# Two-layer trunk with convolution, gating, attention, dense and expert feed-forward

A Trainium2 kernel in raw Bass, and a series of changes to it. Each change is traced through the code, then its result is given.

Each layer's `mix` walks 72 weight units: the sync engine loads a unit into `raw`, ACT writes its `whi` part, the vector engine writes the `wlo` remainder, and PE forms each product from three matmuls. ACT and the vector engine prepare units `AHEAD` = 5 ahead of the one PE consumes. Attention is threaded through the same unit numbers: head hd has slot `SLOT_OF_HEAD[hd]`, and its scores, softmax, transpose and output matmuls sit at fixed offsets from that slot. `bank[7]` collects two heads at a time, the even one in partitions 0–63 and the odd one in 64–127, before ACT copies it to `attn_hi` and the vector engine writes the remainder to `attn_lo`. Counting semaphores such as `o_made`, `o_hi` and `o_lo` order the engines.

## The inputs

The reference program's inputs, by name, type and shape:

~~~text
x: float32 [1, 256, 1024]
mix_norm_g: float32 [2, 1024]
w_in: float32 [2, 1024, 6656]
b_gate: float32 [2, 3072]
conv_dw_w: float32 [2, 31, 512]
conv_dw_b: float32 [2, 512]
conv_ln_g: float32 [2, 512]
conv_ln_b: float32 [2, 512]
conv_out_w: float32 [2, 512, 1024]
sgu_ln_g: float32 [2, 512]
sgu_ln_b: float32 [2, 512]
sgu_ws: float32 [2, 4, 128, 128]
sgu_bs: float32 [2, 4, 128]
sgu_out_w: float32 [2, 512, 1024]
attn_rel_bias: float32 [2, 8, 192]
attn_out_w: float32 [2, 512, 1024]
w_out: float32 [2, 1024, 1024]
ffn_norm_g: float32 [2, 1024]
ffn_w_gate: float32 [1, 1024, 2816]
ffn_w_up: float32 [1, 1024, 2816]
ffn_w_down: float32 [1, 2816, 1024]
moe_router: float32 [1, 1024, 8]
moe_w_gate: float32 [1, 8, 1024, 3584]
moe_w_up: float32 [1, 8, 1024, 3584]
moe_w_down: float32 [1, 8, 3584, 1024]
final_norm_g: float32 [1024]
~~~

## The kernel

This version passes the check below. Parts that the changes do not touch are left out, as marked.

~~~python
from contextlib import ExitStack
import concourse.bass as bass
from concourse import mybir
F32 = mybir.dt.float32
F32R = mybir.dt.float32r
I32 = mybir.dt.int32
U32 = mybir.dt.uint32
ACT = mybir.ActivationFunctionType
ALU = mybir.AluOpType
AX = mybir.AxisListType
P = 128
D, T, L = 1024, 256, 2
KD, NT = D // P, T // P
CW, TAPS, CG = 512, 31, 4
HEADS, HD = 8, 64
CHUNK, N_REL = 64, 192
FT = 2816 // P
NE, FE = 8, 3584
NJ = FE // 512
EPS = 1e-6
NEG = -1e30
RSQRT_SEED = float(0x5F3759DF)
UNIT = 1024
RAW, SPLIT, AHEAD = 12, 6, 5
MIX_UNITS, FFN_UNITS, MOE_UNITS = 72, 3 * FT, 12 * NJ
MIX_A, FFN_A = 44, 2 * FT
MIX_BASE = [0, MIX_UNITS + FFN_UNITS]
FFN_BASE = MIX_UNITS
MOE_BASE = MIX_BASE[1] + MIX_UNITS
A_BASE = [0, MIX_A + FFN_A]
FFN_A_BASE = MIX_A
MOE_A_USES = (A_BASE[1] + MIX_A) // 2
Y_USES = 9
BRANCH_UNIT = [28, 40, 52]
BRANCH_GATE = [8, 0, 16]
SLOT_OF_HEAD = [28 + 2 * h for h in range(HEADS)]
C_MIXG, C_GATEB, C_CONVW, C_CONVB, C_LNG, C_LNB, C_FFNG = 0, 8, 32, 156, 160, 164, 168
C_LAYER = 176
def at(constant, turn, stride):
    return constant if turn is None else turn * stride + constant
class Order:
    def __init__(self, eng, sem):
        self.eng, self.sem, self.n, self.turn, self.stride = eng, sem, 0, None, 0
    def value(self, back=0):
        return at(self.n - back, self.turn, self.stride)
    def mark(self, ins):
        ins.then_inc(self.sem, 1)
        self.n += 1
    def link(self, ins):
        self.mark(ins)
        self.eng.wait_ge(self.sem, self.value())
    def enter(self, turn, stride):
        self.turn, self.stride, self.at_entry = turn, stride, self.n
    def leave(self, turns):
        assert self.n - self.at_entry == self.stride, (self.n - self.at_entry, self.stride)
        self.n = self.at_entry + self.stride * turns
        self.turn, self.stride = None, 0
def trunk(nc, x, w_in, conv_out_w, sgu_out_w, attn_out_w, w_out, ffn_w_gate, ffn_w_up, ffn_w_down,
          moe_router, moe_w_gate, moe_w_up, moe_w_down, params, sgu_ln_g, sgu_ln_b, sgu_wsT, sgu_bs,
          rel_reversed, ffn_norm_g, final_norm_g, out):
    with ExitStack() as ctx:
        def sb(name, shape, dt=F32):
            return ctx.enter_context(nc.sbuf_tensor(name, shape, dt))
        def sem(name):
            return ctx.enter_context(nc.semaphore(name))
# ... lines 66 to 74 left out
        def quarter(a, n, k):
            return a[:, n * 1024:(n + 1) * 1024].rearrange("p (k t) -> p k t", k=k)
# ... lines 77 to 110 left out
        S = probs[:, 0:768].rearrange("p (b n) -> p b n", b=2)
# ... lines 112 to 132 left out
        ones1 = v_att[:, 0, 256:384]
        iota = v_att[:, 1, 0:128]
        top = sb("top", [P, NT, 8])
        topi = sb("topi", [P, NT, 8], U32)
        logit = sb("logit", [P, NT, 8])
        flag = sb("flag", [P, 1], I32)
        extv = wsT[0:HEADS, :, :].rearrange("p a b -> p (a b)")
        iota_i = v_att[:, 1, 128:256].bitcast(I32)
        chosen = sb("chosen", [P, NT, NE + 1])
        rank = sb("rank", [P, NT, NE + 1])
# ... lines 143 to 145 left out
        scratch = nc.dram_tensor("rel_rows", (L, HEADS, 384), F32).ap()
        bank = [ctx.enter_context(nc.psum_tensor(f"bank{n}", [P, 512], F32)) for n in range(8)]
# ... lines 148 to 165 left out
        vn_ready, mix_made, um_ready, um_hi, um_lo = (
            sem("vn_ready"), sem("mix_made"), sem("um_ready"), sem("um_hi"), sem("um_lo"))
        s_made, s_read, s_max, s_exp, p_ready, pt_made, pt_read, o_made, o_hi, o_lo = (
            sem("s_made"), sem("s_read"), sem("s_max"), sem("s_exp"), sem("p_ready"),
            sem("pt_made"), sem("pt_read"), sem("o_made"), sem("o_hi"), sem("o_lo"))
        mrg_ready, mrg_hi_s, mrg_lo_s = sem("mrg_ready"), sem("mrg_hi"), sem("mrg_lo")
        fh_hi_s, fh_lo_s = sem("fh_hi"), sem("fh_lo")
# ... lines 173 to 175 left out
            sem("router_in"), sem("route_const"), sem("logits_made"), sem("gap_ready"), sem("gap_exp"),
            sem("chosen_ready"), sem("rank_made"), sem("flag_ready"))
        pick_ready, gathered, slots_a, slots_v = (
            sem("pick_ready"), sem("gathered"), sem("slots_a"), sem("slots_v"))
        pickT_made, pickT_read = sem("pickT_made"), sem("pickT_read")
        eh_made, eh_hi_s, eh_lo_s = sem("eh_made"), sem("eh_hi"), sem("eh_lo")
        ye_hi_s, ye_lo_s, spread, spread_read = (
            sem("ye_hi"), sem("ye_lo"), sem("spread"), sem("spread_read"))
        last_spread, last_spread_read = sem("last_spread"), sem("last_spread_read")
        final_step, out_ready, out_stored = sem("final_step"), sem("out_ready"), sem("out_stored")
        act_step, dve_step, pool_step = sem("act_step"), sem("dve_step"), sem("pool_step")
        block = ctx.enter_context(nc.Block())
        def pcol(layer, c, n=1, half=False):
            a = layer * C_LAYER + c
            return (par_half if half else par)[:, a:a + n]
        @block.sync
        def _(sp):
            def load(u, view, src, turn=None):
                if u >= RAW:
                    sp.wait_ge(lo_made, at(u - RAW + 1, turn, 12))
                dst = raw[:, u % RAW, :]
                if view > 1:
                    dst = dst.rearrange("p (k n) -> p k n", k=view)
                sp.dma_start(dst, src).then_inc(raw_loaded[u % RAW], 16)
            for i in range(NT):
                sp.dma_start(h[:, i, :], x[0, i * P:(i + 1) * P, :]).then_inc(x_loaded[i], 16)
            def load_mix(layer):
                base = MIX_BASE[layer]
                w = w_in[layer].rearrange("(k p) n -> p k n", p=P)
                u = base
                def columns(c):
                    nonlocal u
                    load(u, KD, w[:, :, c:c + P])
                    u += 1
                def rows(c):
                    nonlocal u
                    for k in range(0, KD, 2):
                        load(u, 2, w[:, k:k + 2, c:c + 512])
                        u += 1
# ... lines 215 to 237 left out
            wd = ffn_w_down[0].rearrange("(f p) n -> f p n", p=P)
            def load_ffn(f, turn=None, down=True):
                u = FFN_BASE + (2 + 3 * (f - 1) if f else 0)
                c = at(f * P, turn, 4 * P)
                load(u, KD, wg[:, :, bass.ds(c, P)], turn)
                load(u + 1, KD, wu[:, :, bass.ds(c, P)], turn)
                if down:
                    src = wd[bass.ds(at(f - 1, turn, 4), 1)].rearrange("a p n -> (a p) n")
                    load(u + 2, 1, src, turn)
# ... lines 247 to 251 left out
                def one(view, src):
                    nonlocal u
                    sp.wait_ge(lo_made, at(u - RAW + 1, e, MOE_UNITS))
                    dst = raw[:, u % RAW, :]
                    sp.dma_start(dst.rearrange("p (k n) -> p k n", k=view), src).then_inc(raw_loaded[u % RAW], 16)
                    u += 1
                def down(j):
                    for k in range(4):
                        one(1, dn[:, 4 * j + k:4 * j + k + 1, :])
# ... lines 261 to 277 left out
            def no_units(rnd):
                for u in range(MOE_BASE + MOE_UNITS * NE * rnd, MOE_BASE + MOE_UNITS * NE * rnd + AHEAD):
                    sp.wait_ge(lo_made, u - RAW + 1)
                    sp.dma_start(raw[0:1, u % RAW, 0:P], params[0:1, 0:P]).then_inc(raw_loaded[u % RAW], 16)
# ... lines 282 to 295 left out
        def _(act):
            order = Order(act, act_step)
            def split_hi(u, turn=None, stride=12):
                act.wait_ge(raw_loaded[u % RAW], at(16 * (u // RAW + 1), turn, 16 * stride // RAW))
                if u >= SPLIT or turn is not None:
                    act.wait_ge(unit_used, at(u - SPLIT + 1, turn, stride))
                act.activation(whi[:, u % SPLIT, :], raw[:, u % RAW, :], ACT.Copy).then_inc(hi_made, 1)
            def norm_sums(n):
                for i in range(NT):
                    if n == 0:
                        act.wait_ge(x_loaded[i], 16)
                    else:
                        act.wait_ge(h_ready, 2 * (n - 1) + i + 1)
                    act.activation(xn_tok[:, i, :], h[:, i, :], ACT.Square,
                                   accum_out=small[:, i:i + 1]).then_inc(sumsq, 1)
            def norm_hi(n, gain):
                for k in range(KD):
                    act.wait_ge(xt_made, 4 * n + k // 2 + 1)
                    act.activation(xT_hi[:, k, :], bank[4 + k // 2][:, (k % 2) * T:(k % 2 + 1) * T],
                                   ACT.Copy, scale=gain[:, k:k + 1]).then_inc(xt_hi, 1)
            def mix(layer):
                base, heads, y0 = MIX_BASE[layer], HEADS * layer, Y_USES * layer
                uses0 = A_BASE[layer] // 2
                def used(u):
                    act.wait_ge(unit_used, base + u + 1)
# ... lines 321 to 330 left out
                for u in range(MIX_UNITS):
                    split_hi(base + u + AHEAD)
                    while u >= 8 and taps_done < min(TAPS, 2 + (u - 8) * 4 // 3):
                        tap(taps_done)
                        taps_done += 1
                    if u < 8 and u % 2 == 0:
                        c = u // 2
                        if c >= 2:
# ... lines 339 to 349 left out
                    elif 16 <= u < 24:
                        used(u)
                        dst = (qT if u < 20 else kT)[:, u % 4, :]
                        act.activation(dst, bank[u % 2][:, 0:T], ACT.Copy).then_inc(a_read[u % 2], 1)
                    elif u == 27:
                        used(u)
                        for i in range(NT):
                            act.activation(v_att[:, i, :], bank[2 + i][:, :], ACT.Copy).then_inc(y_read[i], 1)
                    if 20 <= u < 24:
                        act.wait_ge(bias_turned, 4 * layer + u - 19)
                        act.activation(bias_t[:, 2 * (u - 20):2 * (u - 20) + 2, :],
                                       bank[4 + u % 2][:, :].rearrange("p (a t) -> p a t", a=2),
                                       ACT.Copy).then_inc(bias_read, 1)
                    if u == 19:
                        act.wait_ge(um_ready, layer + 1)
                        act.activation(sgu_hi, um, ACT.Copy).then_inc(um_hi, 1)
                    for b in range(3):
                        g = u - BRANCH_UNIT[b]
                        if 0 <= g < 12 and g % 3 < 2:
                            m, yi = 2 * (g // 3) + g % 3, 4 * b + g // 3
                            parity = m % 2
# ... lines 371 to 373 left out
                            act.activation(gate_t[:, yi % 2, m % 2, :], bank[parity][:, 0:T], ACT.Tanh,
                                           scale=0.5, bias=pcol(layer, C_GATEB + BRANCH_GATE[b] + m, half=True))\
                               .then_inc(a_read[parity], 1)
                    for hd in range(HEADS):
                        s = SLOT_OF_HEAD[hd]
                        if u == s:
                            act.wait_ge(s_max, heads + hd + 1)
                            for q, (a, b) in enumerate(((0, 256), (256, 384))):
                                act.activation(S[:, hd % 2, a:b], S[:, hd % 2, a:b], ACT.Exp,
                                               bias=small[:, 8 + 2 * (hd % 2) + q:9 + 2 * (hd % 2) + q],
                                               accum_out=small[:, 12 + 2 * (hd % 2) + q:13 + 2 * (hd % 2) + q])\
                                   .then_inc(s_exp, 1)
                        if u == s + 3:
                            act.wait_ge(pt_made, heads + hd + 1)
                            if hd >= 2:
                                act.wait_ge(o_made, heads + hd - 1)
                            act.activation(pT[:, hd % 2, :], bank[6][:, 0:384], ACT.Copy).then_inc(pt_read, 1)
                        if u == s + 5 and hd % 2:
                            act.wait_ge(o_made, heads + hd + 1)
                            act.activation(attn_hi[:, hd // 2, :], bank[7][:, 0:T], ACT.Copy).then_inc(o_hi, 1)
                    if u == 33:
                        act.wait_ge(centred, layer + 1)
                        act.activation(csq, cacc[:, :, :], ACT.Square).then_inc(squared, 1)
                    if u == 37:
                        act.wait_ge(conv_norm, layer + 1)
                        for c in range(CG):
                            order.mark(act.activation(csq[:, c, :], cacc[:, c, :], ACT.Tanh,
                                                      scale=pcol(layer, C_LNG + c, half=True),
                                                      bias=pcol(layer, C_LNB + c, half=True)))
                    if u == 38:
                        act.wait_ge(act_step, order.value())
                        for c in range(CG):
                            act.activation(cacc[:, c, :], cacc[:, c, :], ACT.Identity,
                                           scale=pcol(layer, C_LNG + c), bias=pcol(layer, C_LNB + c))\
                               .then_inc(conv_act, 1)
                    if u == 40:
                        act.wait_ge(conv_y, layer + 1)
                        act.activation(conv_hi, cacc[:, :, :], ACT.Copy, scale=0.5).then_inc(conv_hi_s, 1)
                    if u >= BRANCH_UNIT[2] and (u - BRANCH_UNIT[2]) % 3 == 2 and u < 64:
                        pair = (u - BRANCH_UNIT[2]) // 3
                        act.wait_ge(mrg_ready, 4 * layer + pair + 1)
                        act.activation(mrg_hi[:, 2 * pair:2 * pair + 2, :], merged[:, 2 * pair:2 * pair + 2, :],
                                       ACT.Copy, scale=0.5).then_inc(mrg_hi_s, 1)
            def ffn_silu(f, turn=None):
                u = FFN_BASE + (2 + 3 * (f - 1) if f else 0)
                act.wait_ge(unit_used, at(u + 1, turn, 12))
                if f >= 2 or turn is not None:
                    act.wait_ge(a_read[1], at(FFN_A_BASE // 2 + f - 1, turn, 4))
                act.activation(f_sl[:, f % 2, :], bank[0][:, 0:T], ACT.Silu).then_inc(a_read[0], 1)
            def ffn_hi(f, turn=None):
                act.wait_ge(a_read[1], at(FFN_A_BASE // 2 + f + 1, turn, 4))
                if f >= 2 or turn is not None:
                    act.wait_ge(unit_used, at(FFN_BASE + 2 + 3 * (f - 2) + 3, turn, 12))
                act.activation(fh_hi[:, f % 2, :], f_h[:, f % 2, :], ACT.Copy).then_inc(fh_hi_s, 1)
            def ffn_step(f, turn=None):
                u = FFN_BASE + 2 + 3 * (f - 1)
                split_hi(u + AHEAD, turn)
                split_hi(u + 1 + AHEAD, turn)
                ffn_silu(f, turn)
                split_hi(u + 2 + AHEAD, turn)
                ffn_hi(f, turn)
            def expert(rnd, e):
                u0 = MOE_BASE + MOE_UNITS * NE * rnd
                for k in range(MOE_UNITS):
                    split_hi(u0 + k + AHEAD, e, MOE_UNITS)
                    j, q = (0, k) if k < 8 else ((k - 8) // 12 + 1, (k - 8) % 12)
                    if j < NJ and q == 1 and j:
                        expert_hi(rnd, e, j - 1)
                    if j < NJ and q == 3:
                        c = NJ * (NE * rnd) + j
                        act.wait_ge(unit_used, at(u0 + k + 1, e, MOE_UNITS))
                        act.wait_ge(a_read[1], at(MOE_A_USES + c, e, NJ))
                        act.activation(e_sl, bank[0][:, :], ACT.Silu).then_inc(a_read[0], 1)
                    if j == 1 and q == 8:
                        act.wait_ge(pickT_made, at(NE * rnd + 1, e, 1))
                        act.activation(pickT, bank[7][:, 0:T], ACT.Copy).then_inc(pickT_read, 1)
                    if j == NJ - 1 and q == 7:
                        gather_read(9 * rnd + 1, e, (0,))
# ... lines 452 to 454 left out
                for n in range(2):
                    act.activation(ye_hi[:, n * 512:(n + 1) * 512], bank[4 + n][:, :], ACT.Copy).then_inc(ye_hi_s, 1)
            def expert_hi(rnd, e, j):
                act.wait_ge(eh_made, at(NJ * NE * rnd + j + 1, e, NJ))
                act.activation(eh_hi, bank[2][:, :], ACT.Copy).then_inc(eh_hi_s, 1)
            def gather_read(n, e=None, rounds=(0, 2)):
                for r in rounds:
                    act.wait_ge(gathered, at(4 * n + r + 1, e, 4))
                    act.activation(slot_parts[r // 2][:, 0:4, :], bank[3][:, :], ACT.Copy).then_inc(slots_a, 1)
            norm_sums(0)
            for u in range(AHEAD):
# ... lines 466 to 485 left out
            for i in range(NT):
                act.wait_ge(xg_ready, i + 1)
                act.activation(tok_hi[:, i, :], xn_tok[:, i, :], ACT.Copy).then_inc(tok_hi_s, 1)
            for k in range(4):
                act.wait_ge(xt_made, 4 * 3 + k + 1)
                act.activation(routeT[:, 2 * k:2 * k + 2, :], bank[4 + k][:, :].rearrange("p (a t) -> p a t", a=2),
                               ACT.Copy).then_inc(route_read, 1)
            act.wait_ge(gap_ready, 2)
            act.activation(small[:, 24:26], small[:, 20:22], ACT.Exp).then_inc(gap_exp, 1)
# ... lines 495 to 508 left out
        def _(dve):
            order = Order(dve, dve_step)
            def split_lo(u, turn=None, stride=12):
                dve.wait_ge(hi_made, at(u + 1, turn, stride))
                dve.tensor_tensor(wlo[:, u % SPLIT, :], raw[:, u % RAW, :], whi[:, u % SPLIT, :],
                                  ALU.subtract).then_inc(lo_made, 1)
            def newton(v, y, t):
                order.link(dve.tensor_tensor(t, y, y, ALU.mult))
                order.link(dve.scalar_tensor_tensor(t, t, -0.5, v, ALU.mult, ALU.mult))
                order.link(dve.scalar_tensor_tensor(y, t, 1.5, y, ALU.add, ALU.mult))
# ... lines 519 to 561 left out
            def norm_lo(n, gain):
                for k in range(KD):
                    dve.wait_ge(xt_hi, 8 * n + 2 * (k // 2) + 2)
                    dve.scalar_tensor_tensor(xT_lo[:, k, :], bank[4 + k // 2][:, (k % 2) * T:(k % 2 + 1) * T],
                                             gain[:, k:k + 1], xT_hi[:, k, :], ALU.mult, ALU.subtract)\
                       .then_inc(xt_lo, 1)
# ... lines 568 to 580 left out
            def mix(layer):
                base, heads, y0 = MIX_BASE[layer], HEADS * layer, Y_USES * layer
                uses0 = A_BASE[layer] // 2
                def used(u):
                    dve.wait_ge(unit_used, base + u + 1)
# ... lines 586 to 601 left out
                for u in range(MIX_UNITS):
# ... lines 603 to 642 left out
                    for hd in range(HEADS):
                        s, two, par2 = SLOT_OF_HEAD[hd], hd % 2, 2 * (hd % 2)
                        if u == s:
                            dve.wait_ge(s_made, heads + hd + 1)
                            dve.wait_ge(bias_read, 4 * (layer + 1))
                            if hd >= 2:
                                dve.wait_ge(pt_made, heads + hd - 1)
                            order.mark(dve.scalar_tensor_tensor(S[:, two, 0:256], bank[4][:, 0:256], HD ** -0.5,
                                                                bias_t[:, hd, :], ALU.mult, ALU.add))
                            dve.scalar_tensor_tensor(S[:, two, 256:384], bank[4][:, 256:384], HD ** -0.5,
                                                     bias_t[:, hd, P:], ALU.mult, ALU.add).then_inc(s_read, 1)
                            dve.wait_ge(s_read, heads + hd + 1)
                            for q, (a, b) in enumerate(((0, 256), (256, 384))):
                                ins = dve.tensor_reduce(small[:, 8 + par2 + q:9 + par2 + q], S[:, two, a:b],
                                                        AX.X, ALU.max, negate=True)
                                if q:
                                    ins.then_inc(s_max, 1)
                                else:
                                    order.mark(ins)
                        if u == s + 1:
                            dve.wait_ge(s_exp, 2 * (heads + hd + 1))
                            order.link(dve.reciprocal(small[:, 16 + par2:18 + par2], small[:, 12 + par2:14 + par2]))
                            for q, (a, b) in enumerate(((0, 256), (256, 384))):
                                dve.tensor_scalar(S[:, two, a:b], S[:, two, a:b],
                                                  small[:, 16 + par2 + q:17 + par2 + q], None, ALU.mult)\
                                   .then_inc(p_ready, 1)
                        if u == s + 5 and two:
                            dve.wait_ge(o_hi, (heads + hd + 1) // 2)
                            dve.tensor_tensor(attn_lo[:, hd // 2, :], bank[7][:, 0:T], attn_hi[:, hd // 2, :],
                                              ALU.subtract).then_inc(o_lo, 1)
                    if u == 32:
                        dve.wait_ge(mean_made, layer + 1)
                        dve.tensor_tensor(cacc[:, :, :], cacc[:, :, :],
                                          bank[5][:, 0:T].unsqueeze(1).to_broadcast([P, CG, T]),
                                          ALU.subtract).then_inc(centred, 1)
                    if u == 34:
                        dve.wait_ge(var_made, layer + 1)
                        v_st, y_st, t_st = stat[:, 0, :], stat[:, 1, :], stat[:, 2, :]
                        order.link(dve.tensor_scalar(v_st, bank[5][:, T:2 * T], EPS, None, ALU.add))
                        order.link(dve.tensor_scalar(y_st.bitcast(I32), v_st.bitcast(I32), -0.5, RSQRT_SEED,
                                                     ALU.mult, ALU.add))
                        newton(v_st, y_st, t_st)
                    if u == 36:
                        newton(v_st, y_st, t_st)
                        newton(v_st, y_st, t_st)
                        dve.tensor_tensor(cacc[:, :, :], cacc[:, :, :],
                                          stat[:, 1:2, :].to_broadcast([P, CG, T]), ALU.mult).then_inc(conv_norm, 1)
                    if u == 39:
                        dve.wait_ge(conv_act, CG * (layer + 1))
                        dve.scalar_tensor_tensor(cacc[:, :, :], csq, 1.0, cacc[:, :, :], ALU.add, ALU.mult)\
                           .then_inc(conv_y, 1)
                    if u == 40:
                        dve.wait_ge(conv_hi_s, layer + 1)
                        dve.scalar_tensor_tensor(conv_lo, cacc[:, :, :], 0.5, conv_hi, ALU.mult, ALU.subtract)\
                           .then_inc(conv_lo_s, 1)
                    for b in range(3):
                        g = u - BRANCH_UNIT[b]
                        if 0 <= g < 12 and g % 3 == 2:
                            pair, yi = g // 3, 4 * b + g // 3
                            a_uses = uses0 + 10 + 4 * b + pair + 1
                            dve.wait_ge(a_read[0], a_uses)
                            dve.wait_ge(a_read[1], a_uses)
                            used(u)
                            y = bank[2 + yi % 2][:, :].rearrange("p (m t) -> p m t", m=2)
                            dst = merged[:, 2 * pair:2 * pair + 2, :]
                            tmp = dst if b == 0 else mtmp
                            if b == 2 and pair:
                                dve.wait_ge(mrg_ready, 4 * layer + pair)
                            dve.scalar_tensor_tensor(tmp, gate_t[:, yi % 2, :, :], 1.0, y, ALU.add, ALU.mult)\
                               .then_inc(y_read[yi % 2], 1)
                            if b:
# ... lines 714 to 717 left out
                                else:
                                    order.link(ins)
                    if u >= BRANCH_UNIT[2] + 3 and (u - BRANCH_UNIT[2]) % 3 == 0 and u <= 64:
                        pair = (u - BRANCH_UNIT[2]) // 3 - 1
                        merged_lo(layer, pair)
                add_to_h(2 * layer, base + MIX_UNITS - 1)
            def merged_lo(layer, pair):
                dve.wait_ge(mrg_hi_s, 4 * layer + pair + 1)
                dve.scalar_tensor_tensor(mrg_lo[:, 2 * pair:2 * pair + 2, :], merged[:, 2 * pair:2 * pair + 2, :],
                                         0.5, mrg_hi[:, 2 * pair:2 * pair + 2, :], ALU.mult, ALU.subtract)\
                   .then_inc(mrg_lo_s, 1)
            def ffn_mul(f, turn=None):
                u = FFN_BASE + (2 + 3 * (f - 1) if f else 0) + 1
                dve.wait_ge(unit_used, at(u + 1, turn, 12))
                dve.wait_ge(a_read[0], at(FFN_A_BASE // 2 + f + 1, turn, 4))
                dve.tensor_tensor(f_h[:, f % 2, :], f_sl[:, f % 2, :], bank[1][:, 0:T], ALU.mult)\
                   .then_inc(a_read[1], 1)
            def ffn_lo(f, turn=None):
                dve.wait_ge(fh_hi_s, at(f + 1, turn, 4))
                dve.tensor_tensor(fh_lo[:, f % 2, :], f_h[:, f % 2, :], fh_hi[:, f % 2, :], ALU.subtract)\
                   .then_inc(fh_lo_s, 1)
            def ffn_step(f, turn=None):
                u = FFN_BASE + 2 + 3 * (f - 1)
                split_lo(u + AHEAD, turn)
                split_lo(u + 1 + AHEAD, turn)
                ffn_mul(f, turn)
                split_lo(u + 2 + AHEAD, turn)
                ffn_lo(f, turn)
            def build_pick(n, e=None):
                if e is not None:
                    dve.wait_ge(pickT_made, at(n - n // 9, e, 1))
                elif n == 0:
                    dve.wait_ge(pickT_read, 1)
                for i in range(NT):
                    c = bass.ds(at(0 if e is None else 1, e, 1), 1)
                    ins = dve.tensor_scalar(pick[:, i, :], iota, slot[:, i, c], chosen[:, i, c],
                                            ALU.is_equal, ALU.mult)
                    ins.then_inc(pick_ready, 1)
            def gather_read(n, e=None, rounds=(1, 3)):
                for r in rounds:
                    dve.wait_ge(gathered, at(4 * n + r + 1, e, 4))
                    dve.tensor_copy(slot_parts[r // 2][:, 4:8, :],
                                    bank[6][:, :].rearrange("p (k s) -> p k s", k=4)).then_inc(slots_v, 1)
            def expert_lo(rnd, e, j):
                dve.wait_ge(eh_hi_s, at(NJ * NE * rnd + j + 1, e, NJ))
                dve.tensor_tensor(eh_lo, bank[2][:, :].rearrange("p (k s) -> p k s", k=4), eh_hi,
                                  ALU.subtract).then_inc(eh_lo_s, 1)
            def spread_add(n, q, e):
                i, half = divmod(q, 2)
                dve.wait_ge(spread, at(4 * n + q + 1, e, 4))
                part = h[:, i, half * 512:(half + 1) * 512]
                c = bass.ds(at(0, e, 1), 1)
                dve.scalar_tensor_tensor(part, bank[6 + q % 2][:, :], weight[:, i, c], part,
                                         ALU.mult, ALU.add).then_inc(spread_read, 1)
            def expert(rnd, e):
                u0 = MOE_BASE + MOE_UNITS * NE * rnd
                for k in range(MOE_UNITS):
                    split_lo(u0 + k + AHEAD, e, MOE_UNITS)
                    j, q = (0, k) if k < 8 else ((k - 8) // 12 + 1, (k - 8) % 12)
                    if j == 0 and q in (4, 5):
                        spread_add(NE * rnd, q - 4, e)
                    if j == 1 and q in (0, 1):
                        spread_add(NE * rnd, q + 2, e)
                    if 0 < j < NJ and q == 2:
                        expert_lo(rnd, e, j - 1)
                    if j < NJ and q == 7:
                        c = NJ * NE * rnd + j
                        dve.wait_ge(unit_used, at(u0 + k + 1, e, MOE_UNITS))
                        dve.wait_ge(a_read[0], at(MOE_A_USES + c + 1, e, NJ))
                        dve.tensor_tensor(e_h, e_sl, bank[1][:, :], ALU.mult).then_inc(a_read[1], 1)
                    if j == 2 and q == 0:
                        build_pick(9 * rnd + 1, e)
                    if j == NJ - 1 and q == 7:
                        gather_read(9 * rnd + 1, e, (1,))
                        expert_lo(rnd, e, NJ - 1)
# ... lines 793 to 857 left out
            def experts(rnd):
                order.link(dve.tensor_scalar(slot[:, :, :], rank[:, :, :], float(-P * rnd), None, ALU.add))
                build_pick(9 * rnd)
                gather_read(9 * rnd)
                with dve.Fori(0, NE) as e:
                    expert(rnd, e)
# ... lines 864 to 882 left out
        def _(pe):
            def unit(u, view, turn=None, stride=12):
                pe.wait_ge(lo_made, at(u + 1, turn, stride))
                return [w[:, u % SPLIT, :].rearrange("p (k n) -> p k n", k=view) for w in (whi, wlo)]
            def product(out_ap, a, b, first, last):
                pe.matmul(out_ap, a[0], b[0], start=first, stop=False)
                pe.matmul(out_ap, a[0], b[1], start=False, stop=False)
                return pe.matmul(out_ap, a[1], b[0], start=False, stop=last)
            def turned(out_ap, w, c, rhs, k_tiles):
                for k in range(k_tiles):
                    ins = product(out_ap, [w[0][:, k, c:c + P], w[1][:, k, c:c + P]],
                                  [rhs[0][:, k, :], rhs[1][:, k, :]], k == 0, k == k_tiles - 1)
                return ins
# ... lines 896 to 906 left out
            def mix(layer):
# ... lines 908 to 912 left out
                def a_unit(u):
                    nonlocal a_index
                    b = a_index % 2
                    w = unit(base + u, KD)
                    if uses0 + a_index // 2:
                        pe.wait_ge(a_read[b], uses0 + a_index // 2)
                    if a_index == 0:
                        for k in range(KD):
                            pe.wait_ge(xt_lo, 8 * norm + k + 1)
                            ins = product(bank[b][:, 0:T], [w[0][:, k, :], w[1][:, k, :]],
                                          [xT_hi[:, k, :], xT_lo[:, k, :]], k == 0, k == KD - 1)
                    else:
                        ins = turned(bank[b][:, 0:T], w, 0, xs, KD)
                    ins.then_inc(unit_used, 1)
                    a_index += 1
# ... lines 928 to 941 left out
                def y_unit(u, b, pair):
                    yi = 4 * b + pair
                    w = unit(base + u, 4)
                    pe.wait_ge([um_lo, conv_lo_s, o_lo][b], [layer + 1, layer + 1, 4 * layer + 4][b])
                    pe.wait_ge(y_read[yi % 2], y0 + 3 + yi // 2)
                    for m in range(2):
                        ins = turned(bank[2 + yi % 2][:, m * T:(m + 1) * T], w, m * P, branch_parts[b], 4)
                    ins.then_inc(unit_used, 1)
                def sgu_mix():
# ... lines 951 to 954 left out
                    for g in range(4):
                        for n in range(NT):
                            c = (g % 2) * T + n * P
                            ins = pe.matmul(bank[2 + g // 2][:, c:c + P], v_tok[:, n, g * P:(g + 1) * P],
                                            wsT[:, g, :], start=True, stop=True)
                    ins.then_inc(mix_made, 1)
                def scores(hd):
                    r, i = slice(64 * (hd % 2), 64 * (hd % 2) + 64), hd // 2
                    if hd == 0:
                        pe.wait_ge(bias_read, 4 * (layer + 1))
                        pe.wait_ge(a_read[0], uses0 + 10)
                        pe.wait_ge(a_read[1], uses0 + 10)
                    if heads + hd:
                        pe.wait_ge(s_read, heads + hd)
                    pe.matmul(bank[4][:, 0:256], qT[r, i, P:T], kT[r, i, :], start=True, stop=True)
                    pe.matmul(bank[4][:, 256:384], qT[r, i, 0:P], kT[r, i, 0:P], start=True, stop=True)\
                      .then_inc(s_made, 1)
                def turn_p(hd):
                    pe.wait_ge(p_ready, 2 * (heads + hd + 1))
                    if heads + hd:
                        pe.wait_ge(pt_read, heads + hd)
                    for n, c in enumerate((256, 0, 128)):
                        ins = pe.transpose(bank[6][:, n * P:(n + 1) * P], S[:, hd % 2, c:c + P], ident[:, :])
                    ins.then_inc(pt_made, 1)
                def head_out(hd):
                    r = slice(64 * (hd % 2), 64 * (hd % 2) + 64)
                    pe.wait_ge(pt_read, heads + hd + 1)
                    pe.wait_ge(y_read[1], y0 + 3)
                    if heads + hd > 1:
                        pe.wait_ge(o_lo, (heads + hd) // 2)
                    c = slice(hd * HD, (hd + 1) * HD)
                    pe.matmul(bank[7][r, 0:T], v_att[:, 0, c], pT[:, hd % 2, 0:T], start=True, stop=False)
                    pe.matmul(bank[7][r, P:T], v_att[:, 1, c], pT[:, hd % 2, T:384], start=False, stop=True)\
                      .then_inc(o_made, 1)
                def channel_mean(src, c0):
                    for c in range(CG):
                        ins = pe.matmul(bank[5][:, c0:c0 + T], ones[:, :], src[:, c, :], start=c == 0, stop=c == 3)
                    return ins
                def turn_bias(r):
                    pe.wait_ge(bias_ready, layer + 1)
                    if r >= 2:
                        pe.wait_ge(bias_read, 4 * layer + r - 1)
                    pe.matmul(bank[4 + r % 2][:, :], anti[:, :], bias_t[:, 2 * r:2 * r + 2, :],
                              start=True, stop=True).then_inc(bias_turned, 1)
                def extras(u):
                    if u == 18:
                        sgu_mix()
                    if 20 <= u < 24:
                        turn_bias(u - 20)
                    if u == 32:
                        pe.wait_ge(conv_v, 2 * (layer + 1))
                        pe.wait_ge(conv_p, 2 * (layer + 1))
                        channel_mean(cacc, 0).then_inc(mean_made, 1)
                    if u == 34:
                        pe.wait_ge(squared, layer + 1)
                        channel_mean(csq, T).then_inc(var_made, 1)
                    for hd in range(HEADS):
                        if u == SLOT_OF_HEAD[hd]:
                            scores(hd)
                        if u == SLOT_OF_HEAD[hd] + 3:
                            turn_p(hd)
                        if u == SLOT_OF_HEAD[hd] + 6 - hd % 2:
                            head_out(hd)
                for u in range(12):
                    a_unit(u)
                v_units(12, 0)
                for u in range(16, 24):
                    a_unit(u)
                    extras(u)
                v_units(24, 2)
                for b in range(3):
                    for pair in range(4):
                        u = BRANCH_UNIT[b] + 3 * pair
                        for m in range(2):
                            a_unit(u + m)
                            extras(u + m)
                        y_unit(u + 2, b, pair)
# ... lines 1032 to 1036 left out
            def by_token(k, w, parts, first, last):
                for i in range(NT):
                    t = slice(i * P, (i + 1) * P)
                    for n in range(2):
                        c = slice(n * 512, (n + 1) * 512)
                        ins = product(bank[4 + 2 * i + n][:, :], [parts[0][:, k, t], parts[1][:, k, t]],
                                      [w[0][:, 0, c], w[1][:, 0, c]], first, last)
                    if last and i == 0:
                        ins.then_inc(first_tile_made, 1)
                return ins
            def ffn_up(f, turn=None):
                u = FFN_BASE + (2 + 3 * (f - 1) if f else 0)
                for b in range(2):
                    w = unit(u + b, KD, turn)
                    pe.wait_ge(a_read[b], at(FFN_A_BASE // 2 + f, turn, 4))
                    if f == 0 and b == 0:
                        pe.wait_ge(xt_lo, 16)
                    turned(bank[b][:, 0:T], w, 0, [xT_hi, xT_lo], KD).then_inc(unit_used, 1)
            def ffn_down(f, u, turn=None, first=False, last=False):
                w = unit(u, 1, turn)
                pe.wait_ge(fh_lo_s, at(f + 1, turn, 4))
                by_token(f % 2, w, [fh_hi, fh_lo], first, last).then_inc(unit_used, 1)
            def ffn_step(f, turn=None, first=False):
                ffn_up(f, turn)
                ffn_down(f - 1, FFN_BASE + 2 + 3 * (f - 1) + 2, turn, first)
            def gather(n, e, rounds):
                for r in rounds:
                    pe.wait_ge(pick_ready, at(2 * n + 2, e, 2))
                    if r % 2 == 0 and (n or e is not None or r):
                        pe.wait_ge(slots_a, at(2 * n + r // 2, e, 2))
                    if r % 2 == 1 and (n or e is not None or r > 1):
                        pe.wait_ge(slots_v, at(2 * n + r // 2, e, 2))
                    src, b = (tok_hi, tok_lo)[r // 2], bank[3] if r % 2 == 0 else bank[6]
# ... lines 1070 to 1086 left out
                def take(view):
                    nonlocal u
                    u += 1
                    return unit(u - 1, view, e, MOE_UNITS)
                def turn_hidden(j):
                    pe.wait_ge(a_read[1], at(MOE_A_USES + NJ * NE * rnd + j + 1, e, NJ))
                    for k in range(4):
                        ins = pe.transpose(bank[2][:, k * P:(k + 1) * P], e_h[:, k * P:(k + 1) * P], ident[:, :])
                    ins.then_inc(eh_made, 1)
# ... lines 1096 to 1164 left out
            pe.matmul(bank[3][:, 32:40], ones1, chosen[:, 0, 0:NE], start=True, stop=False)
            pe.matmul(bank[3][:, 32:40], ones1, chosen[:, 1, 0:NE], start=False, stop=True).then_inc(rank_made, 1)
            pe.wait_ge(tok_lo_s, 2)
            pe.wait_ge(flag_ready, 1)
# ... lines 1169 to 1184 left out
        def _(pool):
# ... lines 1186 to 1232 left out
            pool.wait_ge(um_lo, 1)
            pool.wait_ge(o_lo, 4)
            layer_params(1)
            conv_taps(1)
            pool.wait_ge(o_lo, 4 * L)
            pool.dma_start(g_ffn_b, ffn_norm_g[1:2, :].partition_broadcast(P)).then_inc(wide_loaded, 16)
            pool.dma_start(g_fin_b, final_norm_g.unsqueeze(0).partition_broadcast(P)).then_inc(wide_loaded, 16)
# ... lines 1240 to 1245 left out
_OUTS = [((1, 256, 1024), "float32")]
def kernel(**inputs):
# ... lines 1248 to 1252 left out
    def columns(v):
        return v.reshape(-1, P).T
# ... lines 1255 to 1270 left out
    for name, v in feed.items():
        v = _np.ascontiguousarray(v)
        arrays[f"in_{name}_dram"] = v
        args.append(nc.dram_tensor(f"in_{name}_dram", v.shape, _mybir.dt.from_np(v.dtype), kind="ExternalInput").ap())
    for i, (shape, dtype) in enumerate(_OUTS):
        dt = _mybir.dt.from_np(_np.dtype(dtype))
        args.append(nc.dram_tensor(f"out_{i}_dram", shape, dt, kind="ExternalOutput").ap())
# ... lines 1278 to 1282 left out
~~~

## The check

Each version is built for the chip and then run in the instruction-level simulator with its race detector on. The run must end, and the outputs must be finite and agree with the reference within bounds. A version can fail by a data race (a PSUM bank conflict among them), a semaphore race, a deadlock, NaN or inf, wrong values, a read of memory that it has not written, or a refusal by the build. The simulator fills memory that was never written with NaN and refuses most reads of bytes that still belong to an earlier tile.

## Change 1, to the kernel above

~~~diff
--- before.py
+++ after.py
@@ -1013,7 +1013,7 @@
                             scores(hd)
                         if u == SLOT_OF_HEAD[hd] + 3:
                             turn_p(hd)
-                        if u == SLOT_OF_HEAD[hd] + 6 - hd % 2:
+                        if u == SLOT_OF_HEAD[hd] + 5:
                             head_out(hd)
                 for u in range(12):
                     a_unit(u)
~~~

The change makes `extras` call `head_out(hd)` at `SLOT_OF_HEAD[hd] + 5` for every head, which moves the even heads one unit earlier. Two things are to be checked: whether every `o_lo` and `pt_read` value that an even head's `head_out` awaits can be reached without work PE issues later, and whether `bank[7]` is fully read for one head pair before the next pair's matmuls write it.

Write s for `SLOT_OF_HEAD[hd]`. An even head awaits `pt_read` at `heads + hd + 1`, raised in ACT's step s + 3 after `turn_p(hd)` in PE unit s + 3. It awaits `o_lo` at `(heads + hd) // 2`, which for hd > 0 is completed by head hd − 1. That head's slot is s − 2, so its `head_out`, its ACT copy and its subtraction all stand at number s + 3. For head 2 that is 35, and `head_out(2)` now stands at 37. Head 0 of layer 1 awaits 4, all from layer 0. Both waits rest on PE work already issued.

Each odd head raises `o_lo` once, by a subtraction that first awaited `o_hi` from ACT's copy. Heads 2, 4 and 6 await 1, 2 and 3, and 5, 6 and 7 in layer 1, so both reads of the previous pair are over before the write. ACT's copy awaits the odd head's `o_made`; until then the even result rests in partitions 0–63. The odd head's `start=True` clears written-bits only in its own quadrants, 64–127, as the Trainium skill's PSUM page states.

Verdict: it passes the check.

Result: the version passed the check.

## Change 2, to the kernel above

~~~diff
--- before.py
+++ after.py
@@ -666,7 +666,7 @@
                                 dve.tensor_scalar(S[:, two, a:b], S[:, two, a:b],
                                                   small[:, 16 + par2 + q:17 + par2 + q], None, ALU.mult)\
                                    .then_inc(p_ready, 1)
-                        if u == s + 5 and two:
+                        if u == s + 6 and two:
                             dve.wait_ge(o_hi, (heads + hd + 1) // 2)
                             dve.tensor_tensor(attn_lo[:, hd // 2, :], bank[7][:, 0:T], attn_hi[:, hd // 2, :],
                                               ALU.subtract).then_inc(o_lo, 1)
@@ -687,7 +687,7 @@
                         newton(v_st, y_st, t_st)
                         dve.tensor_tensor(cacc[:, :, :], cacc[:, :, :],
                                           stat[:, 1:2, :].to_broadcast([P, CG, T]), ALU.mult).then_inc(conv_norm, 1)
-                    if u == 39:
+                    if u == 38:
                         dve.wait_ge(conv_act, CG * (layer + 1))
                         dve.scalar_tensor_tensor(cacc[:, :, :], csq, 1.0, cacc[:, :, :], ALU.add, ALU.mult)\
                            .then_inc(conv_y, 1)
@@ -762,7 +762,7 @@
                 dve.wait_ge(eh_hi_s, at(NJ * NE * rnd + j + 1, e, NJ))
                 dve.tensor_tensor(eh_lo, bank[2][:, :].rearrange("p (k s) -> p k s", k=4), eh_hi,
                                   ALU.subtract).then_inc(eh_lo_s, 1)
-            def spread_add(n, q, e):
+            def spread_add(n, q, e=None):
                 i, half = divmod(q, 2)
                 dve.wait_ge(spread, at(4 * n + q + 1, e, 4))
                 part = h[:, i, half * 512:(half + 1) * 512]
~~~

On the vector engine, the change issues the `attn_lo` subtraction one unit later and the `conv_y` product one unit earlier, and gives `spread_add` a default for `e`. Two things are to be checked: whether `conv_act` can reach its awaited count while the vector engine stands at unit 38, and whether `o_lo` still rises in time for the `head_out` and `y_unit` calls that wait on it.

`conv_act` rises four times per layer in ACT's step 38. Before that, the same step runs head 5's `ACT.Exp` (slot 38), which awaits `s_max` at `heads + 6`. The vector engine raises that `s_max` in its own step 38, inside the head loop, which stands above `if u == 38:`. The Identity calls otherwise follow the step 37 Tanh calls, which await `conv_norm` from vector step 36. Everything ACT needs from the vector engine is therefore issued before the `conv_act` wait. `csq` is ready too, because ACT waits on `act_step` before the Identity calls.

The subtraction for heads 1, 3, 5 and 7 now stands at steps 36, 40, 44 and 48, after ACT's copies at 35, 39, 43 and 47. In layer 0, `head_out` for heads 2, 4 and 6 runs at units 38, 42 and 46 and awaits `o_lo` at 1, 2 and 3. The first `y_unit` that needs all four is unit 54. Each awaited step is earlier than its reader. `e` was a required argument, so the default is never taken.

Verdict: it passes the check.

Result: the version passed the check.

## Change 3, to the kernel above

This one passes the check and is taken as given; later changes start from it.

~~~diff
--- before.py
+++ after.py
@@ -188,6 +188,9 @@
         def pcol(layer, c, n=1, half=False):
             a = layer * C_LAYER + c
             return (par_half if half else par)[:, a:a + n]
+        def head_pair(hd):
+            c = (hd // 2 % 2) * T
+            return bank[7][:, c:c + T]
         @block.sync
         def _(sp):
             def load(u, view, src, turn=None):
~~~

## Change 4, on top of change 3

~~~diff
--- before.py
+++ after.py
@@ -393,7 +393,7 @@
                             act.activation(pT[:, hd % 2, :], bank[6][:, 0:384], ACT.Copy).then_inc(pt_read, 1)
                         if u == s + 5 and hd % 2:
                             act.wait_ge(o_made, heads + hd + 1)
-                            act.activation(attn_hi[:, hd // 2, :], bank[7][:, 0:T], ACT.Copy).then_inc(o_hi, 1)
+                            act.activation(attn_hi[:, hd // 2, :], head_pair(hd), ACT.Copy).then_inc(o_hi, 1)
                     if u == 33:
                         act.wait_ge(centred, layer + 1)
                         act.activation(csq, cacc[:, :, :], ACT.Square).then_inc(squared, 1)
@@ -669,9 +669,9 @@
                                 dve.tensor_scalar(S[:, two, a:b], S[:, two, a:b],
                                                   small[:, 16 + par2 + q:17 + par2 + q], None, ALU.mult)\
                                    .then_inc(p_ready, 1)
-                        if u == s + 5 and two:
+                        if u == s + 6 and two:
                             dve.wait_ge(o_hi, (heads + hd + 1) // 2)
-                            dve.tensor_tensor(attn_lo[:, hd // 2, :], bank[7][:, 0:T], attn_hi[:, hd // 2, :],
+                            dve.tensor_tensor(attn_lo[:, hd // 2, :], head_pair(hd), attn_hi[:, hd // 2, :],
                                               ALU.subtract).then_inc(o_lo, 1)
                     if u == 32:
                         dve.wait_ge(mean_made, layer + 1)
@@ -983,11 +983,11 @@
                     r = slice(64 * (hd % 2), 64 * (hd % 2) + 64)
                     pe.wait_ge(pt_read, heads + hd + 1)
                     pe.wait_ge(y_read[1], y0 + 3)
-                    if heads + hd > 1:
-                        pe.wait_ge(o_lo, (heads + hd) // 2)
+                    if heads + hd > 3:
+                        pe.wait_ge(o_lo, (heads + hd) // 2 - 1)
                     c = slice(hd * HD, (hd + 1) * HD)
-                    pe.matmul(bank[7][r, 0:T], v_att[:, 0, c], pT[:, hd % 2, 0:T], start=True, stop=False)
-                    pe.matmul(bank[7][r, P:T], v_att[:, 1, c], pT[:, hd % 2, T:384], start=False, stop=True)\
+                    pe.matmul(head_pair(hd)[r, :], v_att[:, 0, c], pT[:, hd % 2, 0:T], start=True, stop=False)
+                    pe.matmul(head_pair(hd)[r, P:T], v_att[:, 1, c], pT[:, hd % 2, T:384], start=False, stop=True)\
                       .then_inc(o_made, 1)
                 def channel_mean(src, c0):
                     for c in range(CG):
@@ -1016,7 +1016,7 @@
                             scores(hd)
                         if u == SLOT_OF_HEAD[hd] + 3:
                             turn_p(hd)
-                        if u == SLOT_OF_HEAD[hd] + 6 - hd % 2:
+                        if u == SLOT_OF_HEAD[hd] + 5:
                             head_out(hd)
                 for u in range(12):
                     a_unit(u)
~~~

The change alternates head pairs between the halves of `bank[7]`, relaxes the `o_lo` wait in `head_out` by one pair, and shifts even heads' `head_out` and the `attn_lo` subtraction by one unit. Two things are to be checked: whether PE writes to `bank[7]` stay ordered against reads of its other half, and whether the relaxed `o_lo` count covers the last reads of the half being rewritten.

`head_pair` gives heads 0 and 1 columns 0–255 of `bank[7]`, and heads 2 and 3 columns 256–511. Both halves are one 2 KiB bank. Head 1's subtraction reads partitions 0–127 of it in vector step 30 + 6 = 36. `head_out(2)` writes partitions 0–63 in PE unit 32 + 5 = 37. In layer 0 its `heads + hd` is 2, so `if heads + hd > 3:` skips the `o_lo` wait.

The waits left are `pt_read` at 3, from ACT's step 35, and `y_read[1]` at 3. PE's newest printed vector wait before it is `s_read` at 4 in `scores(4)`, from vector step 34; `turn_p(3)` follows `head_out(2)` in the loop. ACT's newest printed vector wait by its step 35 is `s_max` at 4, also from vector step 34. Neither reaches step 36, so the PE write races the vector read on quadrants 0 and 1. The Trainium skill's PSUM page says disjoint columns do not help: such a pair collides on the chip and can return wrong data.

The relaxed count does cover the rewritten half: head 4 awaits 1, pair 0's subtraction. It protects bytes, while the bank is unprotected.

Verdict: it fails with a data race.

Result: the version failed with a data race.

~~~text
PsumBankConflict: PSUM bank conflict (core 0): PE WRITE(bank7) and the earlier DVE READ(bank7) both use PSUM bank 7, partitions 0-31, and nothing orders them: the earlier instruction is DVE instruction #215 and engine PE is only synchronized with DVE instructions through #204. Two engines may not access one 2048-byte PSUM bank within the same 32-partition quadrant at the same time, reads included and whether or not their bytes overlap (here partitions 0-127 on DVE and 0-63 on PE): the bank is one single-ported RAM per partition and the hardware does not arbitrate. On trn2 the NEFF runs to completion and NRT reports TRAINIUM_NC_ERROR_TYPE_PSUM_COLLISION (NRT_EXEC_COMPLETED_WITH_ERR, code 1004), a colliding read can return corrupted data and a colliding Activation or DVE write is mostly dropped; measured for every pairing of a PE write, an Activation read or write and a DVE read or write in one block, clean across quadrants and across banks. Order the two with a semaphore wait, or put them on different banks. (neuron-cc's scheduler fences such pairs, in a pass concourse does not run; Tile serializes the accesses to each PSUM bank.)
[cut]
~~~

## Change 5, on top of change 3

~~~diff
--- before.py
+++ after.py
@@ -393,7 +393,7 @@
                             act.activation(pT[:, hd % 2, :], bank[6][:, 0:384], ACT.Copy).then_inc(pt_read, 1)
                         if u == s + 5 and hd % 2:
                             act.wait_ge(o_made, heads + hd + 1)
-                            act.activation(attn_hi[:, hd // 2, :], bank[7][:, 0:T], ACT.Copy).then_inc(o_hi, 1)
+                            act.activation(attn_hi[:, hd // 2, :], head_pair(hd), ACT.Copy).then_inc(o_hi, 1)
                     if u == 33:
                         act.wait_ge(centred, layer + 1)
                         act.activation(csq, cacc[:, :, :], ACT.Square).then_inc(squared, 1)
@@ -669,9 +669,9 @@
                                 dve.tensor_scalar(S[:, two, a:b], S[:, two, a:b],
                                                   small[:, 16 + par2 + q:17 + par2 + q], None, ALU.mult)\
                                    .then_inc(p_ready, 1)
-                        if u == s + 5 and two:
+                        if u == s + 6 and two:
                             dve.wait_ge(o_hi, (heads + hd + 1) // 2)
-                            dve.tensor_tensor(attn_lo[:, hd // 2, :], bank[7][:, 0:T], attn_hi[:, hd // 2, :],
+                            dve.tensor_tensor(attn_lo[:, hd // 2, :], head_pair(hd), attn_hi[:, hd // 2, :],
                                               ALU.subtract).then_inc(o_lo, 1)
                     if u == 32:
                         dve.wait_ge(mean_made, layer + 1)
@@ -1016,7 +1016,7 @@
                             scores(hd)
                         if u == SLOT_OF_HEAD[hd] + 3:
                             turn_p(hd)
-                        if u == SLOT_OF_HEAD[hd] + 6 - hd % 2:
+                        if u == SLOT_OF_HEAD[hd] + 5:
                             head_out(hd)
                 for u in range(12):
                     a_unit(u)
~~~

The change makes the `attn_hi` copy and `attn_lo` subtraction read through `head_pair`, issues that subtraction one unit later, and issues even heads' `head_out` one unit earlier. Two things are to be checked: whether the `bank[7]` columns that `head_pair(hd)` names are those `head_out` writes for that pair, and whether the `o_lo` wait in `head_out` can be met under the new unit order.

`head_out` still names `bank[7][r, 0:T]` and `bank[7][r, P:T]`, so every pair's output lands in columns 0–255. The ACT copy and the subtraction now read `head_pair(hd)`, whose start is `(hd // 2 % 2) * T`. For heads 1 and 5 that is 0. For heads 3 and 7 it is 256, so `attn_hi[:, 1, :]`, `attn_hi[:, 3, :]` and their `attn_lo` parts come from columns 256–511.

Those columns are not empty: `norm_hi` reads `bank[7][:, 256:512]` for k = 7. The matmuls' `start=True` clears only written-bits and leaves bytes outside the output in place, as the Trainium skill's PSUM page states. Finite numbers foreign to the attention thus replace heads 2, 3, 6 and 7 in both layers and pass through `y_unit` into the merged sum.

The `o_lo` wait is met. The subtractions stand at vector steps 36, 40 and 44, and `head_out` for heads 2, 4 and 6 at units 37, 41 and 45, awaiting 1, 2 and 3 in layer 0. The kernel runs on and its output is wrong.

Verdict: it gives wrong values.

Result: the version gave wrong values.

~~~text
output 0 (1, 256, 1024): relative error 4.943e-01 (under 2e-2 is asked for); farthest at (0, 189, 960): 1.7103586196899414 for -5.089074611663818
~~~
